# Rework of the last expert unit's down projection, scatter and final norm, with the final-norm weights loaded whole

A Trainium2 kernel in Tile, reviewed for correctness before it was run.

## The reference

~~~python
import jax, jax.numpy as jnp
from jax import lax
import numpy as np
D_MODEL = 1024
BATCH = 1
SEQ = 256
DEPTH = 1
D_MIX = 2 * D_MODEL
D_SSD = D_MIX // 2
D_SC = D_MIX - D_SSD
SSD_HEADDIM = 64
SSD_HEADS = D_SSD // SSD_HEADDIM
SSD_GROUPS = 4
SSD_HPG = SSD_HEADS // SSD_GROUPS
SSD_STATE = 128
SSD_CONV = 4
D_XBC = D_SSD + 2 * SSD_GROUPS * SSD_STATE
CHUNK = 128
SC_GROUPS = 16
SC_CONV = 3
N_META = 16
META_PAD = CHUNK - N_META
IN_COLS = D_SSD + D_XBC + SSD_HEADS + 3 * D_SC
N_EXPERT_GROUPS = 4
EXPERTS_PER_GROUP = 4
N_EXPERTS = N_EXPERT_GROUPS * EXPERTS_PER_GROUP
TOP_K = 2
D_EXPERT = 512
EPS = 1e-6
kernel_name = "hymba_ssd_shortconv_hier_moe_block"
def rmsnorm(x, g):
    xf = x.astype(jnp.float32)
    xf = xf * lax.rsqrt(jnp.mean(xf * xf, axis=-1, keepdims=True) + EPS)
    return (xf * g.astype(jnp.float32)).astype(x.dtype)
def group_rmsnorm(x, g, n_groups):
    shp = x.shape
    xf = x.astype(jnp.float32).reshape(shp[:-1] + (n_groups, shp[-1] // n_groups))
    xf = xf * lax.rsqrt(jnp.mean(xf * xf, axis=-1, keepdims=True) + EPS)
    return (xf.reshape(shp) * g.astype(jnp.float32)).astype(x.dtype)
def causal_dwconv(x, w):
    K = w.shape[0]
    L = x.shape[1]
    xp = jnp.pad(x, ((0, 0), (K - 1, 0), (0, 0)))
    y = xp[:, 0:L] * w[0]
    for k in range(1, K):
        y = y + xp[:, k:k + L] * w[k]
    return y
def ssd_chunked(xs, dt, A, Bm, Cm):
    dtype = xs.dtype
    b, Lp = xs.shape[0], xs.shape[1]
    nc = Lp // CHUNK
    x = xs.reshape(b, nc, CHUNK, SSD_GROUPS, SSD_HPG, SSD_HEADDIM)
    dtc = dt.reshape(b, nc, CHUNK, SSD_GROUPS, SSD_HPG)
    Bc = Bm.reshape(b, nc, CHUNK, SSD_GROUPS, SSD_STATE)
    Cc = Cm.reshape(b, nc, CHUNK, SSD_GROUPS, SSD_STATE)
    dA = jnp.moveaxis(dtc * A.reshape(SSD_GROUPS, SSD_HPG), 2, -1)
    A_cum = jnp.cumsum(dA, axis=-1)
    xdt = x * dtc.astype(dtype)[..., None]
    causal = jnp.tril(jnp.ones((CHUNK, CHUNK), dtype=bool))
    seg = A_cum[..., :, None] - A_cum[..., None, :]
    Lmat = jnp.exp(jnp.where(causal, seg, -jnp.inf)).astype(dtype)
    CB = jnp.einsum('bcqgn,bckgn->bcgqk', Cc, Bc)
    y_diag = jnp.einsum('bcgqk,bcgrqk,bckgrp->bcqgrp', CB, Lmat, xdt)
    decay_states = jnp.exp(A_cum[..., -1:] - A_cum).astype(dtype)
    states = jnp.einsum('bckgn,bcgrk,bckgrp->bcgrpn', Bc, decay_states, xdt)
    chunk_decay = jnp.exp(A_cum[..., -1]).astype(dtype)
    def step(s, inp):
        st, dec = inp
        return dec[..., None, None] * s + st, s
    s0 = jnp.zeros((b, SSD_GROUPS, SSD_HPG, SSD_HEADDIM, SSD_STATE), dtype)
    _, prev = lax.scan(step, s0, (jnp.moveaxis(states, 1, 0), jnp.moveaxis(chunk_decay, 1, 0)))
    prev = jnp.moveaxis(prev, 0, 1)
    decay_out = jnp.exp(A_cum).astype(dtype)
    y_off = jnp.einsum('bcqgn,bcgrpn,bcgrq->bcqgrp', Cc, prev, decay_out)
    return (y_diag + y_off).reshape(b, Lp, SSD_HEADS, SSD_HEADDIM)
def ssd_branch(z, xbc, dt_raw, conv_w, conv_b, dt_bias, A_log, D_skip, norm_g):
    b, L, _ = xbc.shape
    xbc = jax.nn.silu(causal_dwconv(xbc, conv_w) + conv_b)
    xs = xbc[..., :D_SSD].reshape(b, L, SSD_HEADS, SSD_HEADDIM)
    Bm = xbc[..., D_SSD:D_SSD + SSD_GROUPS * SSD_STATE].reshape(b, L, SSD_GROUPS, SSD_STATE)
    Cm = xbc[..., D_SSD + SSD_GROUPS * SSD_STATE:].reshape(b, L, SSD_GROUPS, SSD_STATE)
    dt = jax.nn.softplus((dt_raw + dt_bias).astype(jnp.float32))
    A = -jnp.exp(A_log.astype(jnp.float32))
    def front_pad(t):
        return jnp.pad(t, ((0, 0), (META_PAD, 0)) + ((0, 0),) * (t.ndim - 2))
    y = ssd_chunked(front_pad(xs), front_pad(dt), A, front_pad(Bm), front_pad(Cm))[:, META_PAD:]
    y = y + D_skip[:, None] * xs
    y = y.reshape(b, L, D_SSD)
    return group_rmsnorm(y * jax.nn.silu(z), norm_g, SSD_GROUPS)
def short_conv_branch(gate_b, gate_c, h, conv_w, norm_g):
    v = causal_dwconv(gate_c * h, conv_w)
    return group_rmsnorm(gate_b * v, norm_g, SC_GROUPS)
def hier_moe(u, wg_r, bg_r, we_r, be_r, w_gate, w_up, w_down):
    b, L, d = u.shape
    t = u.reshape(b * L, d)
    p_group = jax.nn.softmax((t @ wg_r + bg_r).astype(jnp.float32), axis=-1)
    g_val, g_idx = lax.top_k(p_group, 1)
    e_logits = (t @ we_r + be_r).astype(jnp.float32).reshape(-1, N_EXPERT_GROUPS, EXPERTS_PER_GROUP)
    sel = jnp.take_along_axis(e_logits, g_idx[:, :, None], axis=1)[:, 0]
    top_v, top_i = lax.top_k(sel, TOP_K)
    top_w = jax.nn.softmax(top_v, axis=-1)
    in_w = jnp.einsum('tk,tke->te', top_w, jax.nn.one_hot(top_i, EXPERTS_PER_GROUP, dtype=jnp.float32))
    grp_w = jax.nn.one_hot(g_idx[:, 0], N_EXPERT_GROUPS, dtype=jnp.float32) * g_val
    combine = (grp_w[:, :, None] * in_w[:, None, :]).reshape(-1, N_EXPERTS).astype(u.dtype)
    out = jnp.zeros_like(t)
    for e in range(N_EXPERTS):
        h = jax.nn.silu(t @ w_gate[e]) * (t @ w_up[e])
        out = out + combine[:, e:e + 1] * (h @ w_down[e])
    return out.reshape(b, L, d)
def setup_inputs(seed: int = 0) -> dict:
    key = jax.random.key(seed)
    ks = jax.random.split(key, 24)
    f32 = jnp.float32
    nrm = lambda k, shp, s: (jax.random.normal(k, shp, f32) * s)
    dt0 = jnp.exp(jax.random.uniform(ks[6], (DEPTH, SSD_HEADS), f32, np.log(1e-3), np.log(1e-1)))
    return {
        "x": jax.random.normal(ks[0], (BATCH, SEQ, D_MODEL), f32),
        "meta_tokens": nrm(ks[1], (N_META, D_MODEL), 1.0),
        "norm_mix": 1.0 + nrm(ks[2], (DEPTH, D_MODEL), 0.02),
        "w_in": nrm(ks[3], (DEPTH, D_MODEL, IN_COLS), D_MODEL ** -0.5),
        "ssd_conv_w": nrm(ks[4], (DEPTH, SSD_CONV, D_XBC), SSD_CONV ** -0.5),
        "ssd_conv_b": nrm(ks[5], (DEPTH, D_XBC), 0.02),
        "dt_bias": dt0 + jnp.log(-jnp.expm1(-dt0)),
        "A_log": jnp.log(jax.random.uniform(ks[7], (DEPTH, SSD_HEADS), f32, 1.0, 16.0)),
        "D_skip": 1.0 + nrm(ks[8], (DEPTH, SSD_HEADS), 0.1),
        "ssd_norm": 1.0 + nrm(ks[9], (DEPTH, D_SSD), 0.02),
        "sc_conv_w": nrm(ks[10], (DEPTH, SC_CONV, D_SC), SC_CONV ** -0.5),
        "sc_norm": 1.0 + nrm(ks[11], (DEPTH, D_SC), 0.02),
        "w_out": nrm(ks[12], (DEPTH, D_MIX, D_MODEL), D_MIX ** -0.5),
        "norm_ffn": 1.0 + nrm(ks[13], (DEPTH, D_MODEL), 0.02),
        "router_group_w": nrm(ks[14], (DEPTH, D_MODEL, N_EXPERT_GROUPS), D_MODEL ** -0.5),
        "router_group_b": nrm(ks[15], (DEPTH, N_EXPERT_GROUPS), 0.01),
        "router_expert_w": nrm(ks[16], (DEPTH, D_MODEL, N_EXPERTS), D_MODEL ** -0.5),
        "router_expert_b": nrm(ks[17], (DEPTH, N_EXPERTS), 0.01),
        "expert_w_gate": nrm(ks[18], (DEPTH, N_EXPERTS, D_MODEL, D_EXPERT), D_MODEL ** -0.5),
        "expert_w_up": nrm(ks[19], (DEPTH, N_EXPERTS, D_MODEL, D_EXPERT), D_MODEL ** -0.5),
        "expert_w_down": nrm(ks[20], (DEPTH, N_EXPERTS, D_EXPERT, D_MODEL), D_EXPERT ** -0.5),
        "norm_final": 1.0 + nrm(ks[21], (D_MODEL,), 0.02),
    }
def reference(x, meta_tokens, norm_mix, w_in, ssd_conv_w, ssd_conv_b, dt_bias, A_log, D_skip,
              ssd_norm, sc_conv_w, sc_norm, w_out, norm_ffn, router_group_w, router_group_b,
              router_expert_w, router_expert_b, expert_w_gate, expert_w_up, expert_w_down,
              norm_final):
    b = x.shape[0]
    meta = jnp.broadcast_to(meta_tokens.astype(x.dtype)[None], (b, N_META, D_MODEL))
    h = jnp.concatenate([meta, x], axis=1)
    o_z = D_SSD
    o_xbc = o_z + D_XBC
    o_dt = o_xbc + SSD_HEADS
    o_b = o_dt + D_SC
    o_c = o_b + D_SC
    for l in range(DEPTH):
        u = rmsnorm(h, norm_mix[l])
        proj = u @ w_in[l]
        y_ssd = ssd_branch(proj[..., :o_z], proj[..., o_z:o_xbc], proj[..., o_xbc:o_dt],
                           ssd_conv_w[l], ssd_conv_b[l], dt_bias[l], A_log[l], D_skip[l], ssd_norm[l])
        y_sc = short_conv_branch(proj[..., o_dt:o_b], proj[..., o_b:o_c], proj[..., o_c:],
                                 sc_conv_w[l], sc_norm[l])
        h = h + jnp.concatenate([y_ssd, y_sc], axis=-1) @ w_out[l]
        u2 = rmsnorm(h, norm_ffn[l])
        h = h + hier_moe(u2, router_group_w[l], router_group_b[l], router_expert_w[l],
                         router_expert_b[l], expert_w_gate[l], expert_w_up[l], expert_w_down[l])
    return rmsnorm(h, norm_final)[:, N_META:]
_drawn_inputs = setup_inputs
def setup_inputs(seed=0):
    import zlib
    import numpy as np
    out = dict(_drawn_inputs(seed))
    spreads = {}
    factors = {'ssd_conv_b': 2.734,
     'ssd_norm': 2.791,
     'sc_norm': 4.348,
     'norm_ffn': 3.066,
     'router_group_b': 64.0,
     'router_expert_b': 6.744,
     'norm_final': 7.586}
    for name, (base, spread) in spreads.items():
        noise = np.random.default_rng([zlib.crc32(name.encode()), seed]).standard_normal(out[name].shape)
        drawn = base * np.exp(spread * noise) if base else spread * noise
        out[name] = __import__('jax').numpy.asarray(drawn.astype(out[name].dtype))
    for name, factor in factors.items():
        out[name] = (out[name] * factor).astype(out[name].dtype)
    return out
~~~

## The kernel before

This version passed the check below.

Parts that the change does not touch are left out, as marked.

~~~python
import concourse.bass as bass
import concourse.tile as tile
from concourse import mybir
from concourse._compat import with_exitstack
from contextlib import ExitStack, nullcontext
F32 = mybir.dt.float32
F32R = mybir.dt.float32r
BF = mybir.dt.bfloat16
I32 = mybir.dt.int32
AF = mybir.ActivationFunctionType
OP = mybir.AluOpType
AX = mybir.AxisListType
PSUM = bass.MemoryType.PSUM
DRAM = bass.MemoryType.DRAM
L, NM, S, D = 272, 16, 256, 1024
KT = 8
NE, CAP = 16, 64
EPS = 1e-6
RING, RING2 = 22, 3
UNITS = 6 * [2] + [4]
FIXED = 6
NX = NE + NE - FIXED
HALVES = [(0, 512), (512, 512)]
DUM = 5
def on_pool(name, c):
    return name not in ("o", "dt") and c % 2 == (name != "c1")
def raw(ap, offset, dims):
    return bass.AP(tensor=ap.tensor, offset=ap.offset + offset, ap=dims)
@with_exitstack
def body(ctx, tc, x, meta_tokens, norm_mix, w_in, ssd_conv_w, ssd_conv_b, dt_bias, A_log, D_skip,
         ssd_norm, sc_conv_w, sc_norm, w_out, norm_ffn, router_group_w, router_group_b,
         router_expert_w, router_expert_b, expert_w_gate, expert_w_up, expert_w_down,
         norm_final, out, dbg=None):
    nc = tc.nc
    V, A, G, T = nc.vector, nc.scalar, nc.gpsimd, nc.tensor
    ctx.enter_context(tc.manual_schedule())
    cp = ctx.enter_context(tc.tile_pool(name="consts", bufs=1))
    ps = ctx.enter_context(tc.tile_pool(name="psum", bufs=2, space=PSUM))
    dr = ctx.enter_context(tc.tile_pool(name="dram", bufs=1, space=DRAM))
    ring = ctx.enter_context(tc.tile_pool(name="ring", bufs=RING))
    def dump(name, ap):
        if dbg is not None and name in dbg:
            nc.sync.dma_start(dbg[name], ap)
    def slot(name, pool=None):
        return (pool or ring).tile([128, 2048], F32, name=name, tag="S")
    def bank(tag, name):
        return ps.tile([128, 512], F32, name=name, tag=tag, bufs=2)
    acc = [[ps.tile([128, 512], F32, name="acc%d%d" % (b, n), bufs=1) for n in range(2)] for b in range(2)]
    CH = [("B", 2048), ("C", 2560), ("xs0", 1024), ("xs1", 1536), ("z0", 0), ("z1", 512),
          ("c0", 4112), ("h0", 5136), ("b0", 3088), ("c1", 4624), ("h1", 5648), ("b1", 3600)]
    NIN = 2 * len(CH)
    NW = NIN + 8
# ... lines 53 to 55 left out
    experts_at = []
    for u, n in enumerate(UNITS):
        for kind in range(3):
            for h in range(2):
                experts_at += [(sum(UNITS[:u]) + i, kind, h) for i in range(n)]
    tile_at = {e: NW + i for i, e in enumerate(experts_at)}
    def load(n, pool=None):
        for j in range(nload[0], min(nload[0] + n, NW + 96)):
            nload[0] += 1
            if pool is None:
                nload[1] += 1
            home[j] = pool
            w = slot("w%d" % j, pool)
            if j < NIN:
                w = w.rearrange("p (k c) -> p k c", k=KT)
                q = 2 if j == 0 else 1
                for i in range(q):
                    nc.sync.dma_start(w[:, :, i * (256 // q):(i + 1) * (256 // q)],
                                      raw(w_in, CH[j // 2][1] + 256 * (j % 2) + i * (256 // q),
                                          [[6160, 128], [128 * 6160, KT], [1, 256 // q]]))
                    for a in between[:3]:
                        nc.sync.dma_start(*a)
                    del between[:3]
            elif j < NW:
                w = w.rearrange("p (k c) -> p k c", k=2)
                nc.sync.dma_start(w, raw(w_out, (j - NIN) * 256 * D, [[D, 128], [128 * D, 2], [1, D]]))
            else:
                place, kind, half_ = experts_at[j - NW]
                src = (expert_w_gate, expert_w_up, expert_w_down)[kind]
                if place < FIXED:
                    rows_ = raw(src, place * D * 512, [[4096, 128], [1, 4096]])
                else:
                    rows_ = src[0, bass.ds(chosen[place - FIXED], 1)].rearrange("e a b -> (e a b)").rearrange(
                        "(p m) -> p m", p=128)
                if j < NW + 92:
                    nc.sync.dma_start(w, rows_[:, 2048 * half_:2048 * half_ + 2048])
                else:
                    pieces = [(0, 1024)] + [(1024 + c, n) for c, n in HALVES]
                    rest_.append([(w[:, c:c + n], rows_[:, 2048 + c:2048 + c + n]) for c, n in pieces])
                    nc.sync.dma_start(*rest_[-1][0])
                    if j == NW + 95:
                        for i in range(1, len(pieces)):
                            for r in rest_:
                                nc.sync.dma_start(*r[i])
            stream[j] = w
    idt = cp.tile([128, 128], F32, name="idt")
    eps = cp.tile([128, 1], F32, name="eps")
    sl = cp.tile([128, CAP], F32, name="sl")
    gf = cp.tile([128, KT], F32, name="gf")
    rk = cp.tile([128, 2, NX], F32, name="rk")
    comb = cp.tile([128, 2, NX], F32, name="comb")
    count16 = cp.tile([128, NE], F32, name="count16")
    chain = cp.tile([128, NE - FIXED, NE - FIXED], F32, name="chain")
    place = cp.tile([128, NE - FIXED], F32, name="place")
    order = cp.tile([128, NE - FIXED], I32, name="order")
    fcol = cp.tile([128, KT], F32, name="fcol")
    lg = cp.tile([128, 2, 20], F32, name="lg")
    cnt = cp.tile([128, 2, 5, 4], F32, name="cnt")
    selg = cp.tile([128, 2, 4], F32, name="selg")
    eu = ExitStack()
    up = eu.enter_context(tc.tile_pool(name="upool", bufs=1, side="right"))
    es = ExitStack()
    bp = es.enter_context(tc.tile_pool(name="bconsts", bufs=1))
    wk = es.enter_context(tc.tile_pool(name="bwork", bufs=2))
    def small(name, cols=L):
        return wk.tile([128, L], F32, name=name, tag="s", bufs=3)[:, :cols]
    v = {}
    xt = slot("xt").rearrange("p (b d) -> p b d", b=2)
    sA = slot("sA")
    gmix = sA[:, 0:1024]
    mt, gmt, mu, blocks = (sA[:, 1024 + 128 * i:1152 + 128 * i] for i in range(4))
    ends = sA[:, 1536:1552]
    st = slot("sB")
    pr, jp, half, half2 = (st[:, 128 * i:128 * i + 128] for i in range(4))
    wdt = st[:, 768:896].rearrange("p (k c) -> p k c", k=KT)
    sC = slot("sC")
    Bt = sC[:, 0:1088].rearrange("p (g t) -> p g t", g=4)
    mask = sC[:, 1088:1488]
# ... lines 134 to 136 left out
    wgr = sC[:, 1872:1904].rearrange("p (k c) -> p k c", k=KT)
    nc.sync.dma_start(mt, raw(meta_tokens, 0, [[128, 128], [1, 128]]))
    for b in range(2):
        for n in range(2):
            nc.sync.dma_start(xt[:, b, 512 * n:512 * n + 512], raw(x, 128 * D * b + 512 * n, [[D, 128], [1, 512]]))
        if b == 0:
            nc.sync.dma_start(gmt, raw(norm_mix, 0, [[0, 16], [128, 8], [1, 128]]))
            nc.sync.dma_start(gmix, raw(norm_mix, 0, [[0, 128], [1, D]]))
    nc.sync.dma_start(wdt, raw(w_in, 3072, [[6160, 128], [128 * 6160, KT], [1, 16]]))
    dtb = bp.tile([32, 1], F32, name="dtb")
    V.memset(dtb, 0.0)
    dsk = bp.tile([2, 8], F32, name="dsk")
    rbias = bp.tile([128, 20], F32, name="rbias")
    alog, ea, ones, nones = (sC[:, 1904 + 16 * i:1920 + 16 * i] for i in range(4))
    norms = bp.tile([128, 8], F32, name="norms")
    row = lambda p, n: raw(p, 0, [[128, n], [1, 128]])
    between += [(pr[a:a + n, :], row(p, n)) for p, a, n in (
        (ssd_conv_b, 0, 16), (ssd_conv_w, 16, 64), (sc_conv_w, 80, 24), (ssd_norm, 104, 8), (sc_norm, 112, 8),
        (norm_ffn, 120, 8))]
    between += [(dtb[:16], raw(dt_bias, 0, [[1, 16], [1, 1]])), (alog, raw(A_log, 0, [[0, 128], [1, 16]])),
                (dsk, raw(D_skip, 0, [[1, 2], [2, 8]])), (gf, raw(norm_ffn, 0, [[KT, 128], [1, KT]])),
                (fcol, raw(norm_final, 0, [[KT, 128], [1, KT]])),
                (wgr, raw(router_group_w, 0, [[4, 128], [512, KT], [1, 4]])),
                (wer, raw(router_expert_w, 0, [[16, 128], [2048, KT], [1, 16]])),
                (rbias[:, 0:4], raw(router_group_b, 0, [[0, 128], [1, 4]])),
                (rbias[:, 4:20], raw(router_expert_b, 0, [[0, 128], [1, 16]]))]
    load(6)
    G.iota(jp, pattern=[[1, 128]], base=0, channel_multiplier=-1, allow_small_or_imprecise_dtypes=True)
    V.memset(eps, EPS)
    V.tensor_scalar(idt, jp, 0.0, None, op0=OP.is_equal)
    warm = bp.tile([128, 1], F32, name="warm")
    A.activation(warm, eps, AF.Sqrt)
    G.iota(half[:2], pattern=[[1, 128]], base=64, channel_multiplier=-64, allow_small_or_imprecise_dtypes=True)
    G.iota(mask[:, 0:256], pattern=[[1, 256]], base=16, channel_multiplier=-1, allow_small_or_imprecise_dtypes=True)
    G.iota(mask[:, 256:400], pattern=[[1, 144]], base=0, channel_multiplier=-1, allow_small_or_imprecise_dtypes=True)
    lowm = bp.tile([128, 4, 4], F32, name="lowm")
    G.iota(lowm, pattern=[[1, 4], [-1, 4]], base=0, channel_multiplier=0, allow_small_or_imprecise_dtypes=True)
    V.memset(zero, 0.0)
    onesb = bp.tile([128, 128], BF, name="onesb")
    V.memset(onesb, 1.0)
    V.memset(ones, 1.0)
    V.memset(nones, -1.0)
    f0 = slot("f0").bitcast(F32R)
    G.iota(count16, pattern=[[1, NE]], base=0, channel_multiplier=0, allow_small_or_imprecise_dtypes=True)
    G.iota(sl, pattern=[[1, CAP]], base=-1024, channel_multiplier=0, allow_small_or_imprecise_dtypes=True)
    mean = bp.tile([128, 2, 32], F32, name="mean")
# ... lines 183 to 189 left out
    sup = bp.tile([128, 128], BF, name="sup")
    V.tensor_scalar(sup, jp, 0.0, None, op0=OP.is_gt)
    uh = up.tile([128, KT, L], F32R, name="uh")
    ul = up.tile([128, KT, L], F32R, name="ul")
    un, rr = {}, {}
    un01 = slot("un")
    def u_squares(b):
        un[b] = un01[:, 1024 * b:1024 * b + 1024]
        for n in range(2):
            c = slice(512 * n, 512 * n + 512)
            A.activation(un[b][:, c], xt[:, b, c], AF.Square, accum_out=norms[:, 3 * n + b:3 * n + b + 1])
    def u_root(b):
        rr[b] = r = norms[:, b:b + 1]
        V.tensor_scalar(r, r, 1.0 / D, EPS, op0=OP.mult, op1=OP.add)
        A.activation(r, norms[:, 3 + b:4 + b], AF.Sqrt, bias=r, scale=1.0 / D)
    def u_scale(b):
        V.reciprocal(rr[b], rr[b])
        for n in range(2):
            c = slice(512 * n, 512 * n + 512)
            V.scalar_tensor_tensor(un[b][:, c], xt[:, b, c], rr[b], gmix[:, c], op0=OP.mult, op1=OP.mult)
    def m_sums():
        A.activation(mu, mt, AF.Square, accum_out=norms[:, 2:3])
        T.matmul(acc[1][1][:, 0:1], blocks, norms[:, 2:3], start=True, stop=True)
    def m_scale():
        r = norms[:, 5:6]
        A.activation(r, acc[1][1][:, 0:1], AF.Sqrt, bias=eps, scale=1.0 / D)
        V.reciprocal(r, r)
        V.scalar_tensor_tensor(mu, mt, r, gmt, op0=OP.mult, op1=OP.mult)
    def m_turn():
        p = acc[1][1][:, 128:256]
        T.transpose(p, mu, idt)
        p = p.rearrange("f (t k) -> f k t", k=KT)
        A.activation(uh[:, :, 0:NM], p, AF.Copy)
        return p
    def m_low(p):
        V.tensor_tensor(ul[:, :, 0:NM], p, uh[:, :, 0:NM].bitcast(F32), op=OP.subtract)
    def x_part(b, n, c0=0, c1=512):
        T.matmul(acc[b][n][:, c0:c1], idt, xt[:, b, 512 * n + c0:512 * n + c1], start=(c0 == 0), stop=False,
                 skip_group_check=True)
    def u_turn(b, q):
        t0 = NM + 128 * b
        p = bank(("pj", "m")[q], "up").rearrange("p (k t) -> p k t", k=4)
        for i in range(4):
            k = 4 * q + i
            T.transpose(p[:, i], un[b][:, k * 128:(k + 1) * 128], idt)
        A.activation(uh[:, 4 * q:4 * q + 4, t0:t0 + 128], p, AF.Copy)
        return p
    def u_low(b, q, p):
# ... lines 238 to 244 left out
    NU = len(units)
# ... lines 246 to 297 left out
    kk = bp.tile([128, 64], F32, name="kk")
# ... lines 299 to 325 left out
    def dt_sums():
# ... lines 327 to 337 left out
        aT = wk.tile([128, 512], F32, name="r", tag="r")[:16, :S]
# ... lines 339 to 341 left out
        adr = dr.tile([16, S], F32, name="adr")
# ... lines 343 to 348 left out
    dcol = bp.tile([128, 8], F32, name="dcol")
    col = bp.tile([128, 128], F32, name="col")
    sel = bp.tile([128, 2, 128], F32R, name="sel")
    wr = bp.tile([128, KT, 32], F32, name="wr")
    four = bp.tile([128, 32], F32, name="four")
    odd = bp.tile([128, 2], F32, name="odd")
# ... lines 355 to 468 left out
    def sums(key, t, n, kind):
# ... lines 470 to 476 left out
        rh, rr[key] = (wk.tile([128, 512], F32, name="r", tag="r")[:, :S].bitcast(F32R) for a in range(2))
# ... lines 478 to 567 left out
    END = len(units)
    HELD = [(0, 0), (0, C + 4), (0, X0 + 3), (0, C + 6), (C, Z + 13, "CX"), (C + 3, Z + 13, "CB"), (C + 3, Z + 4),
# ... lines 570 to 575 left out
    def hold(i):
        for first_, _, *a in HELD:
            if first_ == i and a:
                w = slot("h%d" % len(v))
                v[a[0]] = w if len(a) == 1 else w[:, 0:a[1] * a[2]].rearrange("p (a b) -> p a b", a=a[1])
        if i == C:
            v["Ct"] = v["CX"][:, 0:1024].rearrange("p (g t) -> p g t", g=4)
# ... lines 583 to 588 left out
    def fill(i):
        used = lambda k: min((k + 1) // 2, NW)
        left = lambda k: RING - sum(h[0] <= k <= h[1] for h in HELD) + used(k)
        load(max(0, min(left(k) for k in range(i + 1, END + 1)) - nload[1]))
    V.tensor_reduce(ends, idt.rearrange("p (t k) -> p t k", k=KT), axis=AX.X, op=OP.add)
    V.tensor_copy(blocks.rearrange("p (t k) -> p t k", k=KT), ends[:, :, None].to_broadcast([128, NM, KT]))
    for i in range(DUM):
        T.matmul(acc[0][0][:, 0:128], idt, idt, start=True, stop=True)
    V.tensor_copy(f0, zero.to_broadcast([128, 2048]))
    V.tensor_add(stack, idt[:32, 0:16], idt[:32, 16:32])
    t = {}
    m_sums()
# ... lines 601 to 626 left out
    for i, (name, j, c, t0) in enumerate(units):
# ... lines 628 to 635 left out
        if name == "o":
# ... lines 637 to 639 left out
            if c < 14:
                for b in range(2):
                    out_product(i, b)
        else:
            p = project(i)
            split_lo(i + 2)
            if i == B + 1:
                first(i, p)
            if i:
                second(i - 1)
            if i != B + 1:
                first(i, p)
        fill(i)
        if i == NU - 1 and dbg is not None and "yn" in dbg:
            nc.sync.dma_start(dbg["yn"][:, 0:2048], v["y", 0].rearrange("p t l -> p (t l)"))
        if i == NU - 1:
            eu.close()
            right = ctx.enter_context(tc.tile_pool(name="ring2", bufs=RING2, side="right"))
            load(RING2, right)
    if dbg is not None and "yn" in dbg:
        nc.sync.dma_start(dbg["yn"][:, 2048:4096], v["y", 1].rearrange("p t l -> p (t l)"))
    hh = slot("hh").rearrange("p (b d) -> p b d", b=2)
    hT, turned_ = {}, {}
    lp, part, gt = {}, {}, {}
    hq = bank("m", "hq")
    rp = bank("m", "rp")
    ss = bp.tile([128, 2, 2], F32, name="ssh")
    rs = bp.tile([128, 2], F32, name="rsh")
    mem = bp.tile([128, 2, NE], BF, name="mem")
    last = [NU + 14, NU + 15]
    def h_copy(b, n, c0=0, c1=512):
        (V.tensor_copy if n == 0 else A.copy)(hh[:, b, 512 * n + c0:512 * n + c1], acc[b][n][:, c0:c1])
    def h_squares(b, n):
        A.activation(small("sq", 256).bitcast(BF), acc[b][n], AF.Square, accum_out=ss[:, b, n:n + 1])
    def h_turn(b, q, i0=0, i1=4, p=None):
        p = turned_[b, q, i0] = (p or bank("pj", "hTp"))[:, 0:128 * (i1 - i0)]
        for i in range(i0, i1):
            T.transpose(p[:, 128 * (i - i0):128 * (i - i0) + 128], hh[:, b, 128 * (4 * q + i):128 * (4 * q + i + 1)],
                        idt)
    def h_turned(b, q, i0=0, i1=4):
        if i0 == 0:
            hT[b, q] = wk.tile([128, 512], F32, name="r", tag="r")
        (A.copy if b and q == 0 else V.tensor_copy)(hT[b, q][:, 128 * i0:128 * i1], turned_[b, q, i0])
    def h_first(b):
        V.tensor_scalar(rs[:, b:b + 1], ss[:, b, 0:1], 1.0 / D, EPS, op0=OP.mult, op1=OP.add)
    def h_root(b):
        A.activation(rs[:, b:b + 1], ss[:, b, 1:2], AF.Sqrt, bias=rs[:, b:b + 1], scale=1.0 / D)
    def h_scale(b):
        A.activation(hh[:, b], hh[:, b], AF.Copy, scale=rs[:, b:b + 1])
    def logits(b, q):
        if q == 0:
            lp[b] = bank("pj", "lp")
        for i in range(4):
            T.matmul(lp[b][32 * i:32 * i + 32, 0:128], wr[:, 4 * q + i], hT[b, q][:, 128 * i:128 * i + 128],
                     start=(q == 0), stop=(q == 1), tile_position=(0, 32 * i))
    def logits_part(b):
        part[b] = small("part", 128)
        V.tensor_copy(part[b], lp[b][:, 0:128])
    def logits_sum(b):
        T.matmul((rp, hq)[b][:, 0:32], part[b], four, start=True, stop=True)
    def scores(b):
        V.scalar_tensor_tensor(lg[:, b], (rp, hq)[b][:, 0:20], rs[:, b:b + 1], rbias, op0=OP.mult, op1=OP.add)
    def places(b, step):
        if step == 0:
            l5 = lg[:, b].rearrange("p (s i) -> p s i", i=4)
            gt[b] = small("gt", 80).rearrange("p (s i j) -> p s i j", i=4, j=4)
            V.tensor_tensor(gt[b], l5[:, :, None, :].to_broadcast([128, 5, 4, 4]),
                            l5[:, :, :, None].to_broadcast([128, 5, 4, 4]), op=OP.subtract)
        elif step == 1:
            V.tensor_tensor(gt[b], gt[b], lowm[:, None].to_broadcast([128, 5, 4, 4]), op=OP.is_ge)
        elif step == 2:
            V.tensor_reduce(cnt[:, b], gt[b], axis=AX.X, op=OP.add)
        else:
            V.scalar_tensor_tensor(mem[:, b].rearrange("p (g i) -> p g i", g=4), cnt[:, b, 1:5], 1.5,
                                   cnt[:, b, 0][:, :, None].to_broadcast([128, 4, 4]), op0=OP.is_lt, op1=OP.is_gt)
# ... lines 715 to 720 left out
    def places_of(u):
        e = sum(UNITS[:u])
        e += NE - FIXED if e >= FIXED else 0
        return slice(e, e + UNITS[u])
    def pick(P, u, b):
        n, c = UNITS[u], 128 // UNITS[u]
# ... lines 727 to 734 left out
    def sort_experts(counts):
        m, key = NE - FIXED, place
        t = small("srt", 2 * m * m)
        c = counts[:, FIXED:NE]
        V.scalar_tensor_tensor(key, c, float(NE), count16[:, FIXED:NE], op0=OP.mult, op1=OP.subtract)
        V.tensor_tensor(chain, key[:, None, :].to_broadcast([128, m, m]), key[:, :, None].to_broadcast([128, m, m]),
                        op=OP.is_gt)
# ... lines 742 to 814 left out
    P = bp.tile([128, 2, 128], F32, name="P")
# ... lines 816 to 830 left out
    most = cp.tile([128, 1], F32, name="most")
    mosti = cp.tile([128, 1], I32, name="mosti")
# ... lines 833 to 836 left out
    wk = ctx.enter_context(tc.tile_pool(name="dwork", bufs=1, reuse_waits="tile"))
    free = []
    dump("hh", hh)
    def refill(n):
        for i in range(n):
            if nload[0] < NW + 96:
                load(1, free.pop(0))
    def weights(tm):
        l10 = lg.rearrange("p b (s i) -> p (b s) i", i=4)
# ... lines 846 to 848 left out
        V.tensor_reduce(mx, l10, axis=AX.X, op=OP.max)
        V.tensor_tensor(ex, l10, mx[:, :, None].to_broadcast([128, 10, 4]), op=OP.subtract)
        A.activation(ex, ex, AF.Exp)
        V.tensor_scalar(top, cnt, 1.5, None, op0=OP.is_lt)
        V.memset(top[:, :, 0], 1.0)
        V.tensor_tensor(ex, ex, top.rearrange("p b s i -> p (b s) i"), op=OP.mult)
        V.tensor_reduce(den.rearrange("p b s -> p (b s)"), ex, axis=AX.X, op=OP.add)
        V.reciprocal(den, den)
        V.tensor_tensor(ex, ex, den.rearrange("p b s -> p (b s)")[:, :, None].to_broadcast([128, 10, 4]),
                        op=OP.mult)
# ... lines 859 to 864 left out
        for i in range(3):
            V.tensor_copy(cparts[:, :, :, i], comb)
            if i < 2:
                V.tensor_tensor(comb, comb, cparts[:, :, :, i], op=OP.subtract)
    cparts = wk.tile([128, 2, NX, 3], BF, name="cparts")
    sorting = wk.tile([128, 2 * (NE - FIXED) ** 2], F32, name="sorting", tag="Yl")
    idb = idt.bitcast(BF).rearrange("p (c h) -> p c h", h=2)[:, :, 1]
    def back(P, cm):
        p = bank("m", "ptp")
        n, c = cm.shape[2], 128 // cm.shape[2]
        for b in range(2):
# ... lines 876 to 880 left out
        PT = wk.tile([128, S], F32R, name="PT", tag="PT")
        ws = wk.tile([128, 1], F32, name="ws", tag="ws")
        A.activation(PT, p[:, 0:256], AF.Copy)
        V.tensor_reduce(ws, p[:, 256:259], axis=AX.X, op=OP.add)
        return PT, ws
    def side_by_side(o, X, w, k, first_, last_):
        c = 128 // len(w)
        for s, ws_ in enumerate(w):
            T.matmul(o[c * s:c * s + c], X[:, 128 * k + c * s:128 * k + c * s + c], ws_,
                     start=first_, stop=last_, tile_position=(0, c * s))
    def turned(hb, hd=None):
        hbk = hb.rearrange("p (m k) -> p k m", k=4)
        p = bank("m", "hbp")
        for k in range(4):
            T.transpose(p[:, 128 * k:128 * (k + 1)], hbk[:, k], idt)
        if hd is None:
            hd = wk.tile([128, 512], F32, name="hd", tag="Yl")
        V.tensor_copy(hd, p)
        return hd
    def weighed(y, ws, Y=None):
        Yh, Yl = Y or [wk.tile([128, 512], F32R, name=n, tag=n) for n in ("Yh", "Yl")]
        A.activation(Yh, y, AF.Copy, scale=ws)
        V.scalar_tensor_tensor(Yl, y, ws, Yh.bitcast(F32), op0=OP.mult, op1=OP.subtract)
        return Yh, Yl
    def scatter(b, n, PT, Y, stop=False):
        for part in Y:
            T.matmul(acc[b][n], PT[:, 128 * b:128 * (b + 1)], part, start=False,
                     stop=stop and part is Y[-1], skip_group_check=True)
    def fin_part(q, tag):
        p = bank(tag, "fp")
        for i in range(4):
            T.matmul(p[:, 128 * i:128 * i + 128], on1, dg[:, 4 * q + i], start=True, stop=True)
        V.tensor_copy(fin.rearrange("p (m k) -> p k m", k=KT)[:, 4 * q:4 * q + 4],
                      p.rearrange("p (k m) -> p k m", k=4))
    def w_of(u, kind, k, c, n):
        per, width = (2, 1024) if kind == 2 else (4, 512)
        at_ = k % per * width + c
        e = sum(UNITS[:u])
        return [stream[tile_at[e + i, kind, k // per]][:, at_:at_ + n] for i in range(UNITS[u])]
    def rows(X, p, q):
        V.tensor_tensor(X[:, 4 * q:4 * q + 4], p, gf[:, 4 * q:4 * q + 4][:, :, None].to_broadcast([128, 4, 128]),
                        op=OP.mult)
    h3 = wk.tile([128, 2, D], BF, name="h3")
    tm = wk.tile([128, S], F32, name="tm", tag="PT")
    X = wk.tile([128, KT, 128], F32, name="X")
    for q in range(2):
        rows(X, xp[q], q)
    weights(tm)
    ws0 = wk.tile([128, 1], F32, name="ws", tag="ws")
    P = wk.tile([128, 2, 128], BF, name="P", bufs=2)
# ... lines 931 to 934 left out
    rem = [wk.tile([128, 512], F32R, name="rem", tag=t).bitcast(BF) for t in ("Yh", "Yl")]
    for b in range(2):
        A.activation(hparts[0][b], hh[:, b], AF.Copy)
        if b == 0:
            A.activation(ws0, eps, AF.Silu)
        V.tensor_tensor(hh[:, b], hh[:, b], hparts[0][b], op=OP.subtract)
        A.activation(hparts[1][b], hh[:, b], AF.Copy)
        V.tensor_tensor(rem[b], hh[:, b], hparts[1][b], op=OP.subtract)
    for b in range(2):
        A.activation(hparts[2][b], rem[b], AF.Copy)
    def gather3(P, X, q):
        p = bank("pj", "xp").rearrange("p (k t) -> p k t", k=4)
        for i in range(4):
            for j in range(3):
# ... lines 949 to 953 left out
    done = [NW]
    def used(n):
        for i in range(n):
            free.append(home[done[0]])
            done[0] += 1
        refill(n)
    def over():
        with tc.For_i(0, NE // 2, 1) as iv:
            w = []
            for kind, src in enumerate((expert_w_gate, expert_w_up, expert_w_down)):
                for q in range(4):
                    wt = slot("over%d%d" % (kind, q), free[len(w)]).rearrange("p (s c) -> p s c", s=2)
                    for e in range(2):
                        a = src[0, bass.ds(iv * 2 + e, 1)].rearrange("e a b -> (e a b)").rearrange("(p m) -> p m", p=128)
                        nc.sync.dma_start(wt[:, e], a[:, 1024 * q:1024 * q + 1024])
                    w.append(wt)
            wo = slot("overh", free[12])
            yo = slot("overy", free[13])
            Yo = [yo[:, 512 * i:512 * i + 512].bitcast(F32R) for i in range(2)]
            hbo, Po = wo[:, 0:512], wo[:, 512:640].bitcast(BF).rearrange("p (b n) -> p b n", b=2)
# ... lines 974 to 977 left out
            for r in range(1, S // CAP):
                V.tensor_scalar(rkd, rkd, float(CAP), None, op0=OP.subtract)
                V.tensor_tensor(Po.rearrange("p b (s c) -> p b s c", s=2), sl[:, None, None].to_broadcast([128, 2, 2, CAP]),
                                rkd[:, :, :, None].to_broadcast([128, 2, 2, CAP]), op=OP.is_equal)
                Xo = wk.tile([128, KT, 128], F32, name="X")
# ... lines 983 to 985 left out
                for kind in range(2):
                    g = bank("pj", "gu")
                    for k in range(KT):
                        side_by_side(g, Xo.rearrange("p k t -> p (k t)"),
                                     [w[4 * kind + k // 2][:, e, k % 2 * 512:k % 2 * 512 + 512] for e in range(2)],
                                     k, k == 0, k == KT - 1)
                    if kind == 0:
                        A.activation(hbo, g, AF.Silu)
                    else:
                        V.tensor_mul(hbo, hbo, g)
                hdo = turned(hbo, wo[:, 1024:1536])
                for n in range(2):
                    y = bank("m", "yd")
                    for k in range(4):
                        side_by_side(y, hdo, [w[8 + k][:, e, 512 * n:512 * n + 512] for e in range(2)], k, k == 0,
                                     k == 3)
                    weighed(y, wso, Yo)
                    for b in range(2):
                        scatter(b, n, PTo, Yo)
    rv = nc.values_load(mosti[0:1], min_val=0, max_val=2 * S)
    chosen += nc.values_load_multi_w_load_instructions(
        order[0:1], engines=[mybir.EngineType.SP], min_val=FIXED, max_val=NE - 1,
        skip_runtime_bounds_check_because="a sum of one of the numbers FIXED to NE - 1 and of zeros")[1]
    left = {}
    s3 = wk.tile([128, 2], F32, name="s3")
    s4 = wk.tile([128, 2, 2], F32, name="s4")
    for u, ne in enumerate(UNITS):
        last = u == len(UNITS) - 1
        Xf = X.rearrange("p k t -> p (k t)")
        for kind in range(2):
            g = bank("pj", "gu")
            for k in range(KT):
                side_by_side(g, Xf, w_of(u, kind, k, 0, 512), k, k == 0, k == KT - 1)
                if k % 4 == 3:
                    used(ne)
                for f in left.pop((kind, k), []):
                    f()
            if kind == 0:
                hb = wk.tile([128, 512], F32, name="hb", tag="Yh")
                A.activation(hb, g, AF.Silu)
                if last:
                    ff = slot("fin", free.pop(0))
                    dg, fin = ff[:, 0:1024].rearrange("p (k m) -> p k m", k=KT), ff[:, 1024:2048]
                    oo = slot("o", free.pop(0)).rearrange("p (b d) -> p b d", b=2)
                    on1 = oo[:, 0, 0:128]
                    V.memset(on1, 1.0)
                    V.tensor_tensor(dg, idt[:, None].to_broadcast([128, KT, 128]),
                                    fcol[:, :, None].to_broadcast([128, KT, 128]), op=OP.mult)
                    left[1, 1] = [lambda: fin_part(0, "pj")]
                    left[1, 3] = [lambda: fin_part(1, "m")]
                if not last:
                    Pn = wk.tile([128, 2, 128], BF, name="P", bufs=2)
                    for b in range(2):
                        pick(Pn, u + 1, b)
            else:
                V.tensor_mul(hb, hb, g)
        if last:
            A.activation(s3[:, 0:1], eps, AF.Sqrt)
            hd = turned(hb)
        PT, ws = back(P, cparts[:, :, places_of(u)])
        if not last:
            X = wk.tile([128, KT, 128], F32, name="X")
            gather3(Pn, X, 0)
            hd = turned(hb)
            gather3(Pn, X, 1)
            P = Pn
        ys = [bank("m", "yd") for n in range(2)]
        for k in range(4):
            for y, (c, n) in zip(ys, HALVES):
                side_by_side(y[:, 0:n], hd, w_of(u, 2, k, c, n), k, k == 0, k == 3)
            if k % 2:
                used(ne)
        if last:
            break
        Y = weighed(ys[0], ws)
        def rest(PT=PT, ws=ws, y=ys[1], Y=Y):
            for b in range(2):
                scatter(b, 0, PT, Y)
            return weighed(y, ws)
        keep = []
        left[0, 1] = [lambda f=rest, k=keep: k.append(f())]
        left[0, 3] = [lambda b=b, PT=PT, k=keep: scatter(b, 1, PT, k[0]) for b in range(2)]
    Y0 = [wk.tile([128, 512], F32R, name=n, tag=n) for n in ("Yh", "Yl")]
    Y1 = ff[:, 0:512]
    A.activation(Y0[0], ys[0], AF.Copy, scale=ws)
    V.scalar_tensor_tensor(Y0[1], ys[0], ws, Y0[0].bitcast(F32), op0=OP.mult, op1=OP.subtract)
    for n in range(2):
        A.activation(Y1[:, 256 * n:256 * n + 256], ys[1][:, 256 * n:256 * n + 256], AF.Copy, scale=ws)
    for b in range(2):
        scatter(b, 0, PT, Y0[0:1])
    for b in range(2):
        for c in range(2):
            T.matmul(acc[b][1][:, 256 * c:256 * c + 256], PT.bitcast(F32)[:, 128 * b:128 * (b + 1)],
                     Y1[:, 256 * c:256 * c + 256], start=False, stop=True, skip_group_check=True)
            if b == 0:
                scatter(c, 0, PT, Y0[1:], True)
    def norm_part(b, c0, w):
        c = slice(c0, c0 + w)
        V.scalar_tensor_tensor(oo[:, b, c], acc[b][c0 // 512][:, c0 % 512:c0 % 512 + w], s3[:, b:b + 1], fin[:, c],
                               op0=OP.mult, op1=OP.mult)
        (A if c0 == 512 else nc.sync).dma_start(raw(out, b * 128 * D + c0, [[D, 128], [1, w]]), oo[:, b, c])
    def squares_of(b, n):
        A.activation(oo[:, b, 512 * n:512 * n + 512], acc[b][n], AF.Square, accum_out=s4[:, b, n:n + 1])
    def first_sum(b):
        V.tensor_scalar(s4[:, b, 0:1], s4[:, b, 0:1], 1.0 / D, EPS, op0=OP.mult, op1=OP.add)
    def root(b):
        A.activation(s3[:, b:b + 1], s4[:, b, 1:2], AF.Sqrt, bias=s4[:, b, 0:1], scale=1.0 / D)
    def last_norm():
        squares_of(0, 0)
        first_sum(0)
        squares_of(0, 1)
        root(0)
        V.reciprocal(s3[:, 0:1], s3[:, 0:1])
        for n in range(2):
            squares_of(1, n)
        norm_part(0, 0, 256)
        first_sum(1)
        root(1)
        norm_part(0, 256, 256)
        norm_part(0, 512, 512)
        V.reciprocal(s3[:, 1:2], s3[:, 1:2])
        norm_part(1, 0, 512)
        norm_part(1, 512, 256)
        norm_part(1, 768, 256)
    last_norm()
    with tc.If(rv > CAP):
        over()
        last_norm()
_INS = ["x", "meta_tokens", "norm_mix", "w_in", "ssd_conv_w", "ssd_conv_b", "dt_bias", "A_log", "D_skip",
        "ssd_norm", "sc_conv_w", "sc_norm", "w_out", "norm_ffn", "router_group_w", "router_group_b",
        "router_expert_w", "router_expert_b", "expert_w_gate", "expert_w_up", "expert_w_down", "norm_final"]
def kernel(**inputs):
    import numpy as _np
    import concourse.bacc as _bacc
    from concourse.bass_utils import run_bass_kernel_spmd as _run
    nc = _bacc.Bacc("TRN2", target_bir_lowering=False, num_devices=1, dynamic_dma_scratch_size=64)
    arrays, args = {}, {}
    for name in _INS:
        a = _np.ascontiguousarray(inputs[name])
        arrays["in_" + name] = a
        args[name] = nc.dram_tensor("in_" + name, a.shape, mybir.dt.from_np(a.dtype), kind="ExternalInput").ap()
    o = nc.dram_tensor("out_0", (1, S, D), F32, kind="ExternalOutput").ap()
    with tile.TileContext(nc) as tc:
# ... lines 1129 to 1132 left out
~~~

## The change

The change shortens the tail of the kernel. `norm_final` is loaded once, broadcast to all partitions, into a constant tile `fin`, so the diagonal matmuls that built it are gone. The last unit's down projection is cut into pieces of 512, 256 and 256 columns, so that weighing, scattering and squaring the first half overlap the matmuls of the rest. The final norm then has only the second half's squares left to do.

~~~diff
--- before.py
+++ after.py
@@ -20,8 +20,9 @@
 UNITS = 6 * [2] + [4]
 FIXED = 6
 NX = NE + NE - FIXED
 HALVES = [(0, 512), (512, 512)]
+THIRDS = [(0, 512), (512, 256), (768, 256)]
 DUM = 5
 def on_pool(name, c):
     return name not in ("o", "dt") and c % 2 == (name != "c1")
 def raw(ap, offset, dims):
@@ -107,9 +108,9 @@
     count16 = cp.tile([128, NE], F32, name="count16")
     chain = cp.tile([128, NE - FIXED, NE - FIXED], F32, name="chain")
     place = cp.tile([128, NE - FIXED], F32, name="place")
     order = cp.tile([128, NE - FIXED], I32, name="order")
-    fcol = cp.tile([128, KT], F32, name="fcol")
+    fin = cp.tile([128, D], F32, name="fin")
     lg = cp.tile([128, 2, 20], F32, name="lg")
     cnt = cp.tile([128, 2, 5, 4], F32, name="cnt")
     selg = cp.tile([128, 2, 4], F32, name="selg")
     eu = ExitStack()
@@ -154,9 +155,8 @@
         (ssd_conv_b, 0, 16), (ssd_conv_w, 16, 64), (sc_conv_w, 80, 24), (ssd_norm, 104, 8), (sc_norm, 112, 8),
         (norm_ffn, 120, 8))]
     between += [(dtb[:16], raw(dt_bias, 0, [[1, 16], [1, 1]])), (alog, raw(A_log, 0, [[0, 128], [1, 16]])),
                 (dsk, raw(D_skip, 0, [[1, 2], [2, 8]])), (gf, raw(norm_ffn, 0, [[KT, 128], [1, KT]])),
-                (fcol, raw(norm_final, 0, [[KT, 128], [1, KT]])),
                 (wgr, raw(router_group_w, 0, [[4, 128], [512, KT], [1, 4]])),
                 (wer, raw(router_expert_w, 0, [[16, 128], [2048, KT], [1, 16]])),
                 (rbias[:, 0:4], raw(router_group_b, 0, [[0, 128], [1, 4]])),
                 (rbias[:, 4:20], raw(router_expert_b, 0, [[0, 128], [1, 16]]))]
@@ -655,8 +655,9 @@
         if i == NU - 1:
             eu.close()
             right = ctx.enter_context(tc.tile_pool(name="ring2", bufs=RING2, side="right"))
             load(RING2, right)
+            nc.sync.dma_start(fin, raw(norm_final, 0, [[0, 128], [1, D]]))
     if dbg is not None and "yn" in dbg:
         nc.sync.dma_start(dbg["yn"][:, 2048:4096], v["y", 1].rearrange("p t l -> p (t l)"))
     hh = slot("hh").rearrange("p (b d) -> p b d", b=2)
     hT, turned_ = {}, {}
@@ -905,14 +906,8 @@
     def scatter(b, n, PT, Y, stop=False):
         for part in Y:
             T.matmul(acc[b][n], PT[:, 128 * b:128 * (b + 1)], part, start=False,
                      stop=stop and part is Y[-1], skip_group_check=True)
-    def fin_part(q, tag):
-        p = bank(tag, "fp")
-        for i in range(4):
-            T.matmul(p[:, 128 * i:128 * i + 128], on1, dg[:, 4 * q + i], start=True, stop=True)
-        V.tensor_copy(fin.rearrange("p (m k) -> p k m", k=KT)[:, 4 * q:4 * q + 4],
-                      p.rearrange("p (k m) -> p k m", k=4))
     def w_of(u, kind, k, c, n):
         per, width = (2, 1024) if kind == 2 else (4, 512)
         at_ = k % per * width + c
         e = sum(UNITS[:u])
@@ -1022,18 +1017,8 @@
                     f()
             if kind == 0:
                 hb = wk.tile([128, 512], F32, name="hb", tag="Yh")
                 A.activation(hb, g, AF.Silu)
-                if last:
-                    ff = slot("fin", free.pop(0))
-                    dg, fin = ff[:, 0:1024].rearrange("p (k m) -> p k m", k=KT), ff[:, 1024:2048]
-                    oo = slot("o", free.pop(0)).rearrange("p (b d) -> p b d", b=2)
-                    on1 = oo[:, 0, 0:128]
-                    V.memset(on1, 1.0)
-                    V.tensor_tensor(dg, idt[:, None].to_broadcast([128, KT, 128]),
-                                    fcol[:, :, None].to_broadcast([128, KT, 128]), op=OP.mult)
-                    left[1, 1] = [lambda: fin_part(0, "pj")]
-                    left[1, 3] = [lambda: fin_part(1, "m")]
                 if not last:
                     Pn = wk.tile([128, 2, 128], BF, name="P", bufs=2)
                     for b in range(2):
                         pick(Pn, u + 1, b)
@@ -1048,69 +1033,70 @@
             gather3(Pn, X, 0)
             hd = turned(hb)
             gather3(Pn, X, 1)
             P = Pn
+        if last:
+            break
         ys = [bank("m", "yd") for n in range(2)]
         for k in range(4):
             for y, (c, n) in zip(ys, HALVES):
-                side_by_side(y[:, 0:n], hd, w_of(u, 2, k, c, n), k, k == 0, k == 3)
+                side_by_side(y, hd, w_of(u, 2, k, c, n), k, k == 0, k == 3)
             if k % 2:
                 used(ne)
-        if last:
-            break
         Y = weighed(ys[0], ws)
         def rest(PT=PT, ws=ws, y=ys[1], Y=Y):
             for b in range(2):
                 scatter(b, 0, PT, Y)
             return weighed(y, ws)
         keep = []
         left[0, 1] = [lambda f=rest, k=keep: k.append(f())]
         left[0, 3] = [lambda b=b, PT=PT, k=keep: scatter(b, 1, PT, k[0]) for b in range(2)]
-    Y0 = [wk.tile([128, 512], F32R, name=n, tag=n) for n in ("Yh", "Yl")]
-    Y1 = ff[:, 0:512]
-    A.activation(Y0[0], ys[0], AF.Copy, scale=ws)
-    V.scalar_tensor_tensor(Y0[1], ys[0], ws, Y0[0].bitcast(F32), op0=OP.mult, op1=OP.subtract)
-    for n in range(2):
-        A.activation(Y1[:, 256 * n:256 * n + 256], ys[1][:, 256 * n:256 * n + 256], AF.Copy, scale=ws)
-    for b in range(2):
-        scatter(b, 0, PT, Y0[0:1])
+    oo = slot("o", free.pop(0)).rearrange("p (b d) -> p b d", b=2)
+    Y1 = wk.tile([128, 512], F32, name="Y1", tag="X")
+    def squares_of(b, n):
+        A.activation(oo[:, b, 512 * n:512 * n + 512], acc[b][n], AF.Square, accum_out=s4[:, b, n:n + 1])
+    for i, tag in enumerate(("m", "m", "pj")):
+        c, n = THIRDS[i]
+        y = bank(tag, "yd")[:, :n]
+        for k in range(4):
+            side_by_side(y, hd, w_of(u, 2, k, c, n), k, k == 0, k == 3)
+        if i == 0:
+            Y = weighed(y, ws)
+        elif i == 1:
+            A.activation(Y1[:, 0:256], y, AF.Copy, scale=ws)
+            for part in Y:
+                for b in range(2):
+                    scatter(b, 0, PT, [part], part is Y[1])
+            for b in range(2):
+                squares_of(b, 0)
+        else:
+            V.tensor_scalar(Y1[:, 256:512], y, ws, None, op0=OP.mult)
+    used(2 * ne)
     for b in range(2):
         for c in range(2):
             T.matmul(acc[b][1][:, 256 * c:256 * c + 256], PT.bitcast(F32)[:, 128 * b:128 * (b + 1)],
                      Y1[:, 256 * c:256 * c + 256], start=False, stop=True, skip_group_check=True)
-            if b == 0:
-                scatter(c, 0, PT, Y0[1:], True)
-    def norm_part(b, c0, w):
-        c = slice(c0, c0 + w)
-        V.scalar_tensor_tensor(oo[:, b, c], acc[b][c0 // 512][:, c0 % 512:c0 % 512 + w], s3[:, b:b + 1], fin[:, c],
-                               op0=OP.mult, op1=OP.mult)
-        (A if c0 == 512 else nc.sync).dma_start(raw(out, b * 128 * D + c0, [[D, 128], [1, w]]), oo[:, b, c])
-    def squares_of(b, n):
-        A.activation(oo[:, b, 512 * n:512 * n + 512], acc[b][n], AF.Square, accum_out=s4[:, b, n:n + 1])
     def first_sum(b):
         V.tensor_scalar(s4[:, b, 0:1], s4[:, b, 0:1], 1.0 / D, EPS, op0=OP.mult, op1=OP.add)
     def root(b):
         A.activation(s3[:, b:b + 1], s4[:, b, 1:2], AF.Sqrt, bias=s4[:, b, 0:1], scale=1.0 / D)
     def last_norm():
-        squares_of(0, 0)
-        first_sum(0)
-        squares_of(0, 1)
-        root(0)
-        V.reciprocal(s3[:, 0:1], s3[:, 0:1])
-        for n in range(2):
-            squares_of(1, n)
-        norm_part(0, 0, 256)
-        first_sum(1)
-        root(1)
-        norm_part(0, 256, 256)
-        norm_part(0, 512, 512)
-        V.reciprocal(s3[:, 1:2], s3[:, 1:2])
-        norm_part(1, 0, 512)
-        norm_part(1, 512, 256)
-        norm_part(1, 768, 256)
+        for b in range(2):
+            first_sum(b)
+        for b in range(2):
+            squares_of(b, 1)
+            root(b)
+        for b in range(2):
+            V.reciprocal(s3[:, b:b + 1], s3[:, b:b + 1])
+            for n in range(2):
+                c = slice(512 * n, 512 * n + 512)
+                V.scalar_tensor_tensor(oo[:, b, c], acc[b][n], s3[:, b:b + 1], fin[:, c], op0=OP.mult, op1=OP.mult)
+                A.dma_start(raw(out, b * 128 * D + 512 * n, [[D, 128], [1, 512]]), oo[:, b, c])
     last_norm()
     with tc.If(rv > CAP):
         over()
+        for b in range(2):
+            squares_of(b, 0)
         last_norm()
 _INS = ["x", "meta_tokens", "norm_mix", "w_in", "ssd_conv_w", "ssd_conv_b", "dt_bias", "A_log", "D_skip",
         "ssd_norm", "sc_conv_w", "sc_norm", "w_out", "norm_ffn", "router_group_w", "router_group_b",
         "router_expert_w", "router_expert_b", "expert_w_gate", "expert_w_up", "expert_w_down", "norm_final"]
~~~

## The check

The check is the build for the chip, then a run in the instruction-level simulator with its race detector on. The run must end, and the outputs must be finite and agree with the reference within bounds. The ways it can end:

A. it passes
B. a data race: two accesses to the same memory (SBUF, PSUM or DRAM) that nothing orders, a PSUM bank conflict among them
C. a semaphore race: a wait that different increments can meet, or an increment or clear that is not ordered with a wait and can change what the wait sees
D. deadlock or hang: instructions wait on each other for ever, whether the build finds the cycle, the simulator stops, or the run times out
E. NaN or inf turns up in an output or on the way
F. wrong values: finite, but they differ from the reference by more than the check allows
G. a read of memory that was never written or still holds another tile's data, or an access out of bounds
H. the build refuses the kernel: no space, an operand or instruction that the hardware rules do not allow, or a check of the builder such as low-precision accumulation
I. the chip stops the program with an error

## The review, before the run

**Slots of `dwork` (least trust).** The pool is opened with `bufs=1`, so each tag has one slot, apart from `P` with its own `bufs=2`.
- In the last unit `hd = turned(hb)` takes tag `"Yl"` through `wk.tile([128, 512], F32, name="hd", tag="Yl")`.
- `weighed(y, ws)` creates `Yh` and `Yl` under tags of those names. `Yh` follows `hb`, whose last readers are the transposes in `turned`, so that slot is free. `Yl` follows `hd`.
- The old code ran all down-projection matmuls into both `ys` banks before it made `Yh` and `Yl`. The other units still do.
- The new loop calls `Y = weighed(y, ws)` at `i == 0`. It then reads `hd` again at `i == 1` and `i == 2` through `side_by_side(y, hd, ...)`.
- The last unit has four experts, so each piece is 4 k-steps × 4 experts = 16 matmuls. Thus 32 reads of `hd` follow the first write of `Yl`.

A tile gives up its slot only after all its accessors. The write `V.scalar_tensor_tensor(Yl, ...)` therefore waits for the last `i == 2` matmul.

On the tensor queue, the `i == 1` branch puts `scatter(b, 0, PT, [part], ...)` for `Yl` before the 16 matmuls of `i == 2`. The body runs under `tc.manual_schedule()`, so code order holds. The Trainium skill's page "TensorE: Matmul & The Clock Gate" also says that matmuls start and finish in program order.

The cycle is: `Yl` write → release of `hd` → `i == 2` matmuls → scatter of `Yl` ahead of them → `Yl` write. Nothing visible gives the tag a second slot; only `P` has `bufs=2`. The build should find this as a slot deadlock. If the slot were handed over early instead, the later matmuls would read `Yl` bytes as `hd`.

**`Y1` under tag `"X"`.** The last `X` is read only by the gate and up matmuls, which are finished by then. The write of columns 0:256 by ScalarE and of 256:512 by VectorE both follow later PE work. `Xo` in `over()` comes after `Y1`'s readers. Safe.

**PSUM.** Four `acc` banks plus two each of `pj` and `m` make eight. `hbp`, `ptp`, then pieces 0 and 1 rotate through `m`, and each earlier tile has been evacuated. Piece 2 takes `pj` after the gate bank. No conflict beyond the `Yl` stall.

**Scatter flags.** `part is Y[1]` passes `stop` on the second part only, and `[part][-1]` is that part. Both parts go into `acc[b][0]` before `squares_of(b, 0)`. The `acc[b][1]` matmuls precede `squares_of(b, 1)`. Safe.

**`fin`.** The pattern `[[0, 128], [1, D]]` is the one `gmix` uses. The DMA sits behind the `ring2` loads and is read only in `last_norm`. Safe.

**SBUF space.** `ring` is 22 × 8 KiB and `ring2` is 3 × 8 KiB, 200 KiB together. The skill's SBUF page gives 224 KiB active, and the scratch is set to 64, which leaves about 24 KiB. `cp` is now about 6.3 KiB. The visible `dwork` tiles come to about 15 KiB, so they fit. The visible `bconsts` and `bwork` tiles come to about 12.5 KiB against 17.7 KiB, but some allocations are not shown. A small risk remains.

**Weights and `free`.** `used(2 * ne)` retires the same eight down tiles as before. `oo` takes one freed slot where two were taken. `over()` still finds its 14.

**Final norm.** `first_sum` uses `s4[:, b, 0:1]` after `squares_of(b, 0)`. The overflow path recomputes those squares before the second `last_norm()`. `oo` is squared into and then overwritten in order on tracked tiles. Numerics match the old split: two float32r parts for the first half and fp32 for the second.

Chances: A 5%, B 3%, C 1%, D 76%, E 1%, F 3%, G 6%, H 4%, I 1%.

Forecast: D.

## The result

The version deadlocked.

~~~text
DeadlockException: Deadlock detected!
Tile Yl_3868 (needed by I-3870, InstTensorScalarPtr from kernel.py::904) is waiting for a slot of tag 'Yl' (without tag= or offset=, a tile's tag is its name) of pool 'dwork' (bufs=1); all of that tag's slots are held by hd_3831.
If the tiles on a line above must be live at the same time, raise bufs= for their tag or give some of them another tag.
  line 1114, in kernel: with tile.TileContext(nc) as tc:
~~~

## The repair

A later version passed the same check. Against the failing version:

~~~diff
--- before.py
+++ after.py
@@ -1046,27 +1046,28 @@
         def rest(PT=PT, ws=ws, y=ys[1], Y=Y):
             for b in range(2):
                 scatter(b, 0, PT, Y)
             return weighed(y, ws)
         keep = []
         left[0, 1] = [lambda f=rest, k=keep: k.append(f())]
         left[0, 3] = [lambda b=b, PT=PT, k=keep: scatter(b, 1, PT, k[0]) for b in range(2)]
     oo = slot("o", free.pop(0)).rearrange("p (b d) -> p b d", b=2)
     Y1 = wk.tile([128, 512], F32, name="Y1", tag="X")
+    Y = [wk.tile([128, 512], F32R, name="Yh", tag="Yh"), slot("Y", free.pop(0)).bitcast(F32R)[:, 0:512]]
     def squares_of(b, n):
         A.activation(oo[:, b, 512 * n:512 * n + 512], acc[b][n], AF.Square, accum_out=s4[:, b, n:n + 1])
     for i, tag in enumerate(("m", "m", "pj")):
         c, n = THIRDS[i]
         y = bank(tag, "yd")[:, :n]
         for k in range(4):
             side_by_side(y, hd, w_of(u, 2, k, c, n), k, k == 0, k == 3)
         if i == 0:
-            Y = weighed(y, ws)
+            weighed(y, ws, Y)
         elif i == 1:
             A.activation(Y1[:, 0:256], y, AF.Copy, scale=ws)
             for part in Y:
                 for b in range(2):
                     scatter(b, 0, PT, [part], part is Y[1])
             for b in range(2):
                 squares_of(b, 0)
         else:
             V.tensor_scalar(Y1[:, 256:512], y, ws, None, op0=OP.mult)
~~~

## Which parts matter

Each of these was run through the same check:

- only the part of the repair at lines 1055 to 1055 (from `def squares_of(b, n):`) of the failing version: deadlocked, as before
- only the part of the repair at lines 1063 to 1063 (from `Y = weighed(y, ws)`) of the failing version: deadlocked ("DeadlockException: Deadlock detected! / Tile Yh_3757 (needed by I-3759, InstActivation from kernel.py::903) is waiting for a slot of tag 'Yh' (without tag= or offset=, a tile's tag is its name) of pool 'dwork' (bufs=1); all of that tag's slots are held by Yh_3740. / If the tiles on a line above must be live at the same time, raise bufs= for their tag or give some of them another tag.")

## Why

**The shared slot.** `dwork` is opened with `bufs=1`, so tag `"Yl"` has one slot. Two tiles of the last unit use it. `turned` makes `hd` with `name="hd", tag="Yl"`, and `weighed(y, ws)` makes a tile named `Yl` under the tag of that name.

**Code order.** The holder comes first: `hd = turned(hb)` runs before the tail loop. The waiter is made at `i == 0`, in `Y = weighed(y, ws)`. Its first write is `V.scalar_tensor_tensor(Yl, ...)`. Counting from the hunk that puts `def scatter` at line 906, that write is line 904, the line in the message.

`hd` is still needed after that write. Each piece runs 4 values of `k` times 4 experts, so pieces 1 and 2 read `hd` in 32 more matmuls. The slot comes free only after the last of them.

**The cycle.**
- The `Yl` write waits for `hd` to be released, which needs the matmuls of piece 2.
- Those matmuls stand on the tensor queue behind `scatter(b, 0, PT, [part], part is Y[1])`, issued in the `i == 1` branch.
- The scatter of the second part reads `Yl`, so it waits for the write.

The message names these two tiles: `Tile Yl_3868` waits, and the slot is "held by hd_3831".

The earlier version had the same sharing and passed. There all down-projection matmuls into both `ys` banks preceded the weighing, so `hd` had no reader left. The other units keep that order.

**The repair.** One new line builds `Y` from a `Yh` tile and a ring slot, `slot("Y", free.pop(0)).bitcast(F32R)[:, 0:512]`. The call becomes `weighed(y, ws, Y)`, so `weighed` writes into that pair and allocates nothing. The second part no longer needs tag `"Yl"`, and `hd` can live until piece 2 is done. This is a cure: the two live tiles get separate memory, and the later version passed the whole check. With `oo` it pops two entries of `free`, as many as the earlier version popped for `ff` and `oo`.

**The parts alone.** Both lines are needed.
- The new line alone deadlocked as before, because `weighed(y, ws)` still makes its own `Yl`.
- The changed call alone deadlocked on `Yh`. The last trip breaks before `Y = weighed(ys[0], ws)`, so `Y` is then the pair left from `u == 5`. Writing it again in the tail keeps its `Yh` alive past the `weighed` call inside `rest`, which runs in the last unit's gate loop and wants the same slot. On this reading `Yh_3740` is the old tile and `Yh_3757` the one from `rest`.

The `fin` load, the `THIRDS` split, `Y1` and the new final norm stay in the passing version, and the repair does not touch them. The three-way split matters in that it puts `hd` reads after the weighing and, for piece 2, behind the scatter of `Yl` on the tensor queue.

**What is not settled.** No run shows whether the reads of piece 1 alone would deadlock; by the tensor queue alone they need not. No run tries a separate tag for `hd`, more `bufs`, or the scatter moved after piece 2.

## On a chip

This version never reached a chip, because the build stopped on it. By the code the wait is real: kept as real waits, the same order on the tensor queue would leave TensorE and VectorE waiting on each other, and the Trainium skill's page "Debugging Trainium Hangs" lists an unsatisfiable set of dependencies as a cause of hangs. If the slot were instead given up early, the matmuls of piece 2, which follow the scatter of `Yl`, would read `Yl` data as `hd`; this follows from the code and was not run.

## The review in hindsight

The review forecast D, named the tag and both tiles that the tool reported, and gave a cycle that explains them. The deciding step was to compare the order of matmuls and weighing before and after: "The old code ran all down-projection matmuls into both `ys` banks before it made `Yh` and `Yl`." It then counted "32 reads of `hd`" after the first write of `Yl`, and found the scatter of `Yl` ahead of piece 2 on the tensor queue. The message confirms holder and waiter.

It also judged `Yh` safe because it follows `hb`, and `Y1` safe under tag `"X"`. The passing version keeps both tags in use, which agrees. The small doubt about SBUF space is answered for the passing version, which built; the review had left it at a low chance.

## What to carry to other kernels

When a step is split so that its consumer starts before all pieces are done, list the tiles that the later pieces still read and look for a new tile of the same tag written in between. With one slot per tag, sharing is sound only while the old tile's last reader does not depend on the new tile's first write, queue order included. When a helper is given an output buffer, check that the variable passed is a fresh tile: one left from an earlier loop trip lengthens that tile's life and can block the same tag elsewhere.
